# A change to a kernel

A Trainium2 kernel in Tile. Each change is traced through the code before it is run; then its result is given, and at the end why.

## The inputs

From the reference program:

~~~python
D_MODEL = 1024
BATCH = 1
SEQ = 256
DEPTH = 1
CONV_WIDTH = 512
CONV_KERNEL = 31
N_HEADS = 8
QK_NOPE_DIM = 64
QK_ROPE_DIM = 32
V_HEAD_DIM = 64
Q_LORA_RANK = 384
KV_LORA_RANK = 256
ROPE_THETA = 10000.0
Q_BLOCK = 128
QK_HEAD_DIM = QK_NOPE_DIM + QK_ROPE_DIM
MLA_WIDTH = N_HEADS * V_HEAD_DIM
D_FF = 2816
FFN_KERNEL = 3
N_BRANCHES = 2
NORM_EPS = 1e-6
IN_SPLITS = (2 * CONV_WIDTH, Q_LORA_RANK, KV_LORA_RANK, QK_ROPE_DIM, N_BRANCHES * D_MODEL)
D_IN = 2 * CONV_WIDTH + Q_LORA_RANK + KV_LORA_RANK + QK_ROPE_DIM + N_BRANCHES * D_MODEL
DEPTH_2 = 2
CHUNK = 64
RMS_EPS = 1e-6
POOL_WINDOWS = (2, 4, 8, 16)
N_POOL_GROUPS = len(POOL_WINDOWS)
POOL_WIDTH = D_MODEL // 2
POOL_GROUP = POOL_WIDTH // N_POOL_GROUPS
CONV_CH = D_MODEL // 2
CONV_K = 3
MIX_IN0 = POOL_WIDTH + 3 * CONV_CH
HEAD_DIM = 64
N_Q_HEADS = D_MODEL // HEAD_DIM
N_KV_HEADS = 2
Q_PER_KV = N_Q_HEADS // N_KV_HEADS
WINDOW = 128
WINDOW_CHUNKS = -(-WINDOW // CHUNK)
N_BUCKETS = 32
MAX_DISTANCE = 128
def setup_inputs(seed=0):
    out = dict(first_inputs(seed))
    for name, value in second_inputs(seed + 1).items():
        if name != "x":
            out[name + "_2"] = value
    return out
def setup_inputs(seed=0):
    import zlib
    import numpy as np
    out = dict(_drawn_inputs(seed))
    spreads = {}
    factors = {'conv_ln_b': 2.702,
     'q_norm_g': 8.0,
     'kv_norm_g': 3.246,
     'ev_norm_ffn_2': 3.09,
     'od_norm_mix_2': 3.952,
     'od_sinks_2': 64.0,
     'od_b_o_2': 10.242,
     'od_norm_ffn_2': 2.67,
     'final_norm_2': 23.222,
     'od_b_qkv_2': 3.76}
    for name, (base, spread) in spreads.items():
        noise = np.random.default_rng([zlib.crc32(name.encode()), seed]).standard_normal(out[name].shape)
        drawn = base * np.exp(spread * noise) if base else spread * noise
        out[name] = __import__('jax').numpy.asarray(drawn.astype(out[name].dtype))
    for name, factor in factors.items():
        out[name] = (out[name] * factor).astype(out[name].dtype)
    return out
~~~

## The kernel

This version passes the check below. Parts that the changes do not touch are left out, as marked.

~~~python
import math
from collections import deque
from contextlib import ExitStack
import numpy as np
import concourse.bass as bass
import concourse.bacc as bacc
import concourse.tile as tile
from concourse import mybir
from concourse.bass_utils import run_bass_kernel_spmd
F32 = mybir.dt.float32
F32R = mybir.dt.float32r
I32 = mybir.dt.int32
AF = mybir.ActivationFunctionType
ALU = mybir.AluOpType
AX = mybir.AxisListType
PSUM = bass.MemoryType.PSUM
T = 256
D = 1024
KD = 8
FF = 2816
KF = 22
FE = 3584
NE = 8
H1 = 8
EPS = 1e-6
BAND = 384
TWO_PI = 6.283185307179586
# ... lines 28 to 30 left out
NCAP = 128
EARLY = 0
MANUAL = False
N_MORE = 5
LEAD0 = 8
LEAD1 = 13
N_HALF = 5
AHEAD = 3
NBG = 5
PG = 8
HASTE = 300
CONV_FIRST = 15
BRIEF = {"hl", "bias", "xqh", "xql", "K", "Q", "gate", "V", "P", "cy", "csq"}
PLAIN = {("conv_in", 0), ("conv_in", 1)} | {("gates", i) for i in range(PG)}
N_MM = 5
N_RAW = 6
N_PAIR = 26
def _tiles(w, cols, k0=0, kn=None):
    kt = w.shape[0] // 128
    kn = kt if kn is None else kn
    v = w.reshape(kt, 128, w.shape[1])[k0:k0 + kn][:, :, cols]
    return np.ascontiguousarray(v.transpose(1, 0, 2)).reshape(128, -1)
def _span(a, n):
    return np.arange(a, a + n)
def _perm_heads():
    return np.concatenate([np.concatenate([_span(64 * i, 64), _span(64 * (8 + i), 64)]) for i in range(8)])
def _dense_chunks():
    out = []
    def full(name, tag, k, starts, n=256):
        for s in starts:
            out.append((name, tag, _span(s, n), 0, k))
    for a in (0, 512, 256, 768):
        full("w_in", "conv_in", 8, [a])
# ... lines 64 to 67 left out
    for i in range(3):
        out.append(("w_in", "lat", qkv[256 * i:256 * i + 256], 0, 8))
    full("w_in", "gates", 8, [1696 + 256 * i for i in range(EARLY)])
    for half in range(2):
        cols = []
        for h in range(4 * half, 4 * half + 4):
            b = 96 * h
            cols += [_span(b, 96), _span(b + 80, 16), _span(b + 64, 16)]
        out.append(("w_uq", "uq", np.concatenate(cols), 0, 3))
    kn = np.concatenate([_span(128 * h, 64) for h in range(8)])
    vn = kn + 64
    out.append(("w_ukv", "ukv", np.concatenate([kn, vn]), 0, 2))
    full("w_in", "gates", 8, [1696 + 256 * i for i in range(EARLY, 8)])
    full("w_conv_out", "conv_out", 4, [0, 512], 512)
# ... lines 82 to 85 left out
    def down(name, tag):
        for c in range(4):
            for k0, kn in ((0, 8), (8, 8), (16, 6)):
                out.append((name, tag, _span(256 * c, 256), k0, kn))
    down("w_ffn_down", "down1")
    full("ev_w_in_2", "ev_in", 8, [0, 256, 1024, 1536, 1280, 1792, 512, 768])
# ... lines 92 to 95 left out
    down("ev_ffn_down_2", "down2")
    out.append(("od_w_qkv_2", "kv", _span(1024, 256), 0, 8))
    q = _perm_heads()
    for i in range(4):
        out.append(("od_w_qkv_2", "q", q[256 * i:256 * i + 256], 0, 8))
    full("od_w_o_2", "od_out", 8, [0, 256, 512, 768])
    return out
CHUNKS = _dense_chunks()
SIZES = [len(c[2]) * c[4] for c in CHUNKS]
STARTS = np.concatenate([[0], np.cumsum(SIZES)]).astype(np.int64) * 128
_VECS = [
# ... lines 107 to 109 left out
    ("ev_conv_w_2", 12), ("ev_norm_ffn_2", 8), ("od_norm_mix_2", 8), ("b_q", 8), ("b_kv", 2),
    ("od_b_o_2", 8), ("od_norm_ffn_2", 8), ("od_router_2", 64), ("trig", 3), ("count", 64),
]
POFF = {}
NP = 0
# ... lines 115 to 117 left out
def _vec(a):
    a = np.asarray(a)
    a = a.reshape(-1, a.shape[-1])
    r, c = a.shape
    return np.ascontiguousarray(a.reshape(r, c // 128, 128).transpose(2, 1, 0)).reshape(128, -1)
def _trig_columns():
    inv = (1.0 / (np.float32(10000.0) ** (np.arange(0, 32, 2, dtype=np.float32) / np.float32(32)))).astype(np.float32)
    p = np.arange(128)
    freq = inv[p % 16]
    turn = np.where(p < 96, 0.25, np.where(p < 112, 0.5, 0.0)).astype(np.float32)
    phase = (turn.astype(np.float64) * TWO_PI).astype(np.float32)
    return np.stack([freq, turn, phase], 1).astype(np.float32)
def _counts():
    t = np.arange(16, dtype=np.float32) + 1
    rows = [np.float32(1.0) / np.minimum(t, np.float32(w)) for w in (2, 4, 8, 16)]
    return np.broadcast_to(np.concatenate(rows).astype(np.float32), (128, 64))
def _buckets():
    nb, ex = 16, 8
    rel = np.arange(BAND) - 255
    n = np.abs(rel)
    nf = np.maximum(n, 1).astype(np.float32)
    large = ex + (np.log(nf / np.float32(ex)) / np.float32(math.log(128 / ex)) * np.float32(nb - ex)).astype(np.int32)
    large = np.minimum(large, nb - 1)
    b = np.where(rel > 0, nb, 0) + np.where(n < ex, n, large)
    return (np.arange(32)[:, None] == b[None, :]).astype(np.float32)
def _at(j, part):
    if part == 4:
        return 6 * j + 8 if j < 6 else 40
    return part + (6 * j - 2 if j else 0)
def _square_consts():
    i = np.eye(128, dtype=np.float32)
    u = np.triu(np.ones((128, 128), np.float32), 1)
    j = np.broadcast_to(np.arange(128, dtype=np.float32), (128, 128))
    return np.concatenate([i, u, j], 1)
def _layout(a):
# ... lines 153 to 156 left out
    wd = np.empty(int(STARTS[-1]), np.float32)
    for (name, _, cols, k0, kn), s, z in zip(CHUNKS, STARTS, SIZES):
        wd[s:s + 128 * z] = _tiles(g[name], cols, k0, kn).reshape(-1)
    o = np.ascontiguousarray(g["od_w_o_2"][_perm_heads()])
    for i, c in enumerate(CHUNKS):
        if c[1] == "od_out":
            wd[STARTS[i]:STARTS[i + 1]] = _tiles(o, c[2]).reshape(-1)
    we = np.empty((NE, 42, 128, 2048), np.float32)
    for n, base in (("od_exp_gate_2", 0), ("od_exp_up_2", 2)):
        w = g[n].reshape(NE, 2, 4, 128, 7, 512).transpose(0, 4, 1, 3, 2, 5).reshape(NE, 7, 2, 128, 2048)
        for j in range(7):
            we[:, _at(j, base):_at(j, base) + 2] = w[:, j]
    w = g["od_exp_down_2"].reshape(NE, 7, 2, 2, 128, 1024).transpose(0, 1, 2, 4, 3, 5).reshape(NE, 7, 2, 128, 2048)
    for j in range(7):
        we[:, _at(j, 4):_at(j, 4) + 2] = w[:, j]
    g["b_q"] = g["od_b_qkv_2"][:1024][_perm_heads()]
    g["b_kv"] = g["od_b_qkv_2"][1024:]
    g["trig"], g["count"] = _trig_columns(), _counts()
    g["od_router_2"] = np.ascontiguousarray(g["od_router_2"].T)
    pv = np.empty((128, NP), np.float32)
    for n, (s, c) in POFF.items():
        pv[:, s:s + c] = g[n] if n in ("trig", "count") else _vec(g[n])
    return {
        "x_t": np.ascontiguousarray(g["x"][0].reshape(T, 8, 128).transpose(2, 1, 0)).reshape(128, 2048),
# ... lines 181 to 184 left out
        "sinks": g["od_sinks_2"].reshape(1, 16),
        "final": g["final_norm_2"].reshape(1, D),
    }
class Stream:
    def __init__(self, k, srcs, plain):
        self.k, self.srcs, self.plain, self.wide, self.lead = k, srcs, plain, None, LEAD0
        self.loaded = self.split = self.used = 0
        self.halves = [(i, q) for i, (_, n) in enumerate(srcs) for q in range(1 if i in plain else -(-n // 1024))]
        self.raw, self.parts = {}, {}
    def load(self, upto):
        nc = self.k.nc
        while self.loaded < min(upto, len(self.srcs)):
            i = self.loaded
            ap, n = self.srcs[i]
            more = self.wide is not None and (i - self.wide) % (N_RAW + N_MORE) < N_MORE
            t = (self.k.more if more else self.k.raw).tile([128, 2048], F32, name="raw")
            nc.sync.dma_start(t[:, :n], ap)
            self.raw[i] = t
            self.loaded += 1
    def halve(self):
        nc = self.k.nc
        i, q = self.halves[self.split]
        self.split += 1
        self.load(i + 1)
        t, n = self.raw[i], self.srcs[i][1]
        if i in self.plain:
            self.parts[i] = [(t, None, n)]
            return
        n = min(1024, n - 1024 * q)
        hi = self.k.whi.tile([128, 1024], F32R, name="whi")
        lo = self.k.wlo.tile([128, 1024], F32R, name="wlo")
        v = t[:, 1024 * q:1024 * q + n]
        nc.scalar.activation(hi[:, :n], v, AF.Copy)
        nc.vector.tensor_sub(lo[:, :n], v, hi[:, :n].bitcast(F32))
        self.parts.setdefault(i, []).append((hi, lo, n))
    def next(self, kn):
        i = self.used
        self.load(i + self.lead)
        while self.split < len(self.halves) and (self.halves[self.split][0] <= i or self.ahead(i) < AHEAD):
            self.halve()
        self.used += 1
        cols = self.srcs[i][1] // kn
        out = []
        for hi, lo, n in self.parts.pop(i):
            out += [(hi[:, c:c + cols], lo if lo is None else lo[:, c:c + cols]) for c in range(0, n, cols)]
        return out
    def ahead(self, i):
        return sum(len(v) for j, v in self.parts.items() if j > i)
class Act:
    def __init__(self, tiles):
        self.p = tiles
    def __getitem__(self, i):
        return self.p[i // 2][:, i % 2]
class Body:
    def __init__(self, tc, ctx, aps, dbg=None, stop=None):
        self.tc, self.nc, self.ctx, self.a, self.dbg_aps, self.stop = tc, tc.nc, ctx, aps, dbg or {}, stop
        self.bg = deque()
    def dbg(self, name, act, n=128):
        if name in self.dbg_aps:
            for i, t in enumerate(act.p):
                t = t if t.dtype == F32 else t.bitcast(F32)
                self.nc.gpsimd.dma_start(self.dbg_aps[name][:n, 2 * i:2 * i + 2], t[:n])
    def par(self, name, i=0, n=1):
        s, _ = POFF[name]
        return self.vecs[:, s + i:s + i + n]
    def pair(self, name, dt=F32, shape=(128, 2, 256)):
        return (self.bp if name in BRIEF and self.bp else self.pp).tile(list(shape), dt, name=name, tag="pair")
    def act(self, name, n, dt=F32):
        return Act([self.pair(name, dt) for _ in range(n // 2)])
    def parts(self, name, n=8):
        return self.act(name + "h", n, F32R), self.act(name + "l", n, F32R)
    def row(self, name, shape=(128, 256), dt=F32):
        return self.rp.tile(list(shape), dt, name=name, tag="row")
    def small(self, name, n):
        return self.sm.tile([128, n], F32, name=name, tag=f"s{n}")
    def bank(self, shape=(128, 2, 256), name="mm", bufs=N_MM):
        return self.ps.tile(list(shape), F32, name=name, bufs=bufs)
    def aux(self, shape=(128, 2, 256)):
        return self.bank(shape, "aux", 8 - N_MM)
    def run_bg(self, n=1):
        for _ in range(n):
            while self.bg:
                g = self.bg[0]
                if next(g, "end") == "end":
                    self.bg.popleft()
                    continue
                self.bg.rotate(-1)
                break
    def drain_bg(self):
        while self.bg:
            self.run_bg()
    def mm(self, out, a, b, start, stop):
        self.nc.tensor.matmul(out, a, b, start=start, stop=stop, skip_group_check=True)
    def next(self, kn):
        self.w = self.st.next(kn)
    def mm3(self, ps, kn, nf, x, k0=0, first=True, last=True, c0=0):
        for k, (hi, lo) in enumerate(self.w):
            xh, xl = (None, None) if lo is None else (x[0][k0 + k], x[1][k0 + k])
            for f in range(nf):
                cs = slice(c0 + 128 * f, c0 + 128 * f + 128)
                if lo is None:
                    self.mm(ps[:, f], hi[:, cs], x[2][k0 + k], first and k == 0 and f == 0, last and k == kn - 1)
                    continue
                self.mm(ps[:, f], hi[:, cs], xh, first and k == 0 and f == 0, False)
                self.mm(ps[:, f], hi[:, cs], xl, False, False)
                self.mm(ps[:, f], lo[:, cs], xh, False, last and k == kn - 1)
    def dense(self, x, kn=8, c0=0, new=True, k0=0):
        if new:
            self.next(kn)
        ps = self.bank()
        self.mm3(ps, kn, 2, x, k0, c0=c0)
        return ps
    def halve(self, h, l, src, scale=None):
        nc = self.nc
        if scale is None:
            nc.scalar.activation(h, src, AF.Copy)
            nc.vector.tensor_sub(l, src, h.bitcast(F32))
        else:
            nc.scalar.activation(h, src, AF.Identity, scale=scale)
            nc.vector.scalar_tensor_tensor(l, src, scale, h.bitcast(F32), op0=ALU.mult, op1=ALU.subtract)
    def halve_scaled(self, dst, j, src, name):
        for f in range(2):
            self.halve(dst[0][2 * j + f], dst[1][2 * j + f], src[:, f], self.par(name, 2 * j + f))
    def stat(self):
        return {"acc": self.pair("acc"), "n": 0}
    def stat_add(self, s, v):
        nc = self.nc
        if s["n"] == 0:
            nc.scalar.activation(s["acc"], v, AF.Square)
        else:
            sq = self.pair("sq")
            nc.scalar.activation(sq, v, AF.Square)
            nc.vector.tensor_add(s["acc"], s["acc"], sq)
        s["n"] += 1
    def total(self, tiles):
        ps = self.aux()
        for i, t in enumerate(tiles):
            self.mm(ps[:, 0], self.ones, t, i == 0, i == len(tiles) - 1)
        return ps[:, 0]
    def inv_rms(self, name, ps, n):
        r = self.row(name)
        self.nc.scalar.activation(r, ps, AF.Sqrt, scale=1.0 / n, bias=self.eps)
        self.nc.vector.reciprocal(r, r)
        return r
    def stat_rms(self, name, s, n=D):
        return self.inv_rms(name, self.total([s["acc"][:, 0], s["acc"][:, 1]]), n)
    def both(self, t):
        return t[:, None, :].to_broadcast([128, 2, 256])
    def body(self):
        tc, nc, ctx, a = self.tc, self.nc, self.ctx, self.a
        self.n_raw = N_RAW
        pool = lambda n, b, **kw: ctx.enter_context(tc.tile_pool(name=n, bufs=b, **kw))
        self.cp = pool("cp", 1)
        self.raw, self.whi, self.wlo = pool("rawp", self.n_raw), pool("whip", N_HALF), pool("wlop", N_HALF)
        self.sm, self.rp, self.pp = pool("sm", 8), pool("rp", 8), pool("pp", N_PAIR)
        self.brief = ExitStack()
        self.bp = self.brief.enter_context(tc.tile_pool(name="bp", bufs=4 * N_MORE))
        self.ps = pool("psp", 1, space=PSUM)
        self.dram = pool("dramp", 1, space=bass.MemoryType.DRAM)
        if MANUAL:
            ctx.enter_context(tc.manual_schedule())
        else:
            ctx.enter_context(tc.manual_schedule(engines={mybir.EngineType.SP}))
        wd, we = a["w_dense"], a["w_exp"]
        srcs = [(bass.AP(tensor=wd.tensor, offset=wd.offset + int(s), ap=[[z, 128], [1, z]]), z)
                for s, z in zip(STARTS, SIZES)]
        srcs += [(we[e, i], 2048) for e in range(NE) for i in range(42)]
        plain = {i for i, c in enumerate(CHUNKS) if (c[1], sum(d[1] == c[1] for d in CHUNKS[:i])) in PLAIN}
        self.st = Stream(self, srcs, plain)
        self.x = self.act("x", 8)
        self.vecs = self.cp.tile([128, NP], F32, name="vecs")
        nc.scalar.dma_start(self.vecs, a["vecs"])
        for i in range(4):
            nc.sync.dma_start(self.x.p[i], a["x_t"][:, 512 * i:512 * i + 512].rearrange("p (k t) -> p k t", t=T))
        self.sq = self.cp.tile([128, 384], F32, name="squares")
        nc.gpsimd.dma_start(self.sq, a["squares"])
        self.ident, self.upper, self.iota = (self.sq[:, 128 * i:128 * i + 128] for i in range(3))
        self.ones = self.cp.tile([128, 128], F32, name="ones")
        nc.vector.memset(self.ones, 1.0)
        self.eps = self.cp.tile([128, 1], F32, name="eps")
        nc.vector.memset(self.eps, EPS)
        self.st.load(3)
        self.identr = self.cp.tile([128, 128], F32R, name="identr")
        self.first_norm()
        for f in (self.block1, self.ffn1, self.even, self.ffn2, self.odd, self.moe):
            f()
            if self.stop == f.__name__:
                return
    def first_norm(self):
# ... lines 374 to 376 left out
        for f in range(8):
            nc.scalar.activation(xg[f], self.x[f], AF.Identity, scale=self.par("norm1_g", f))
        for p in self.x.p:
            self.stat_add(s, p)
# ... lines 381 to 389 left out
    def trig(self):
        nc = self.nc
        pi = self.row("posi", dt=I32)
        nc.gpsimd.dma_start(pi, self.a["pos"].partition_broadcast(128).rearrange("p a t -> p (a t)"))
        self.tg = self.row("trig")
        ang, n = self.tg, self.row("turns")
        nc.vector.tensor_copy(n, pi)
        nc.vector.tensor_scalar(ang, n, self.par("trig", 0), None, op0=ALU.mult)
        nc.vector.tensor_scalar(n, ang, 1.0 / TWO_PI, self.par("trig", 1), op0=ALU.mult, op1=ALU.add)
        nc.vector.tensor_scalar(n, n, 12582912.0, None, op0=ALU.add)
        nc.vector.tensor_scalar(n, n, -12582912.0, None, op0=ALU.add)
        for c in (C1, C2, C3):
            nc.vector.scalar_tensor_tensor(ang, n, -c, ang, op0=ALU.mult, op1=ALU.add)
        nc.vector.tensor_scalar(ang, ang, self.par("trig", 2), None, op0=ALU.add)
        nc.vector.tensor_scalar(ang, ang, -3.1415925, 3.1415925, op0=ALU.max, op1=ALU.min)
        nc.scalar.activation(ang, ang, AF.Sin)
    def block1(self):
        nc = self.nc
        u = self.cp.tile([128, 4, 286], F32, name="wide")
        self.wide = u
        nc.gpsimd.memset(u[:, :, :15], 0.0)
        nc.gpsimd.memset(u[:, :, 271:], 0.0)
        for i in range(2):
            x = self.xn if i else self.xg
            val, gate, z = self.dense(x), self.dense(x), self.pair("z")
            y = u[:, 2 * i:2 * i + 2, 15:271]
# ... lines 416 to 423 left out
        for i in range(3):
            p = self.dense(self.xn)
            if i < 2:
                nc.scalar.activation(lat.p[i], p, AF.Copy)
            else:
                nc.scalar.activation(lat[4], p[:, 0], AF.Copy)
                nc.vector.tensor_mul(t[64:96, 0], p[64:96, 1], self.tg[64:96])
                nc.vector.tensor_mul(t[64:96, 1], p[96:, 1], self.tg[96:])
# ... lines 432 to 437 left out
        for name, a, b, n in (("q", 0, 3, 384), ("kv", 3, 5, 256)):
            sq = self.act("lsq", 4)
            for k in range(a, b):
                nc.scalar.activation(sq[k - a], lat[k], AF.Square)
# ... lines 442 to 448 left out
        def gate():
            p = self.dense(self.xn)
            nc.scalar.activation(gates.p[self.gate_i], p, AF.Copy)
            self.gate_i += 1
            self.run_bg(NBG)
        for _ in range(EARLY):
            gate()
        cb = self.both(self.tg)
        for half in range(2):
# ... lines 458 to 472 left out
        V = []
# ... lines 474 to 488 left out
        for _ in range(CONV_FIRST):
# ... lines 490 to 492 left out
        for _ in range(EARLY, 8):
# ... lines 494 to 515 left out
    def project(self, y, gname, bias=None):
        s, xn = self.stat(), self.parts("xn")
        for j in range(4):
            self.residual(j, self.dense(y), s, xn, gname, bias)
        self.rstd, self.xn = self.stat_rms("rstd", s), xn
    def residual(self, j, ps, s, xn, gname, bias=None):
        nc = self.nc
        x = self.x.p[j]
        if bias is None:
            nc.vector.tensor_add(x, ps, x)
        else:
            for f in range(2):
                nc.vector.scalar_tensor_tensor(x[:, f], ps[:, f], self.par(bias, 2 * j + f), x[:, f],
                                               op0=ALU.add, op1=ALU.add)
        self.stat_add(s, x)
        if xn is not None:
            self.halve_scaled(xn, j, x, gname)
# ... lines 533 to 549 left out
        sq = self.act("csq", 4)
# ... lines 551 to 563 left out
    def mla(self, V, o):
        nc = self.nc
        scale = 96.0 ** -0.5
        P, PT = {}, {}
# ... lines 568 to 583 left out
        def turn(h):
            ps = self.aux()
            for k in range(2):
                for q in range(2):
                    nc.tensor.transpose(ps[:, k, 128 * q:128 * q + 128], P[h][:, q, 128 * k:128 * k + 128], self.ident)
            t = self.pair("PT")
            nc.scalar.activation(t, ps, AF.Copy)
            PT[h] = t
# ... lines 592 to 608 left out
    def ffn_mul(self, g, u):
        h, l = self.pair("hh", F32R), self.pair("hl", F32R)
        self.nc.vector.tensor_mul(g, g, u)
        self.halve(h, l, g)
        self.hid[0].p.append(h)
        self.hid[1].p.append(l)
    def down(self, done):
        for j in range(4):
            ps = self.bank()
            for k0, kn in ((0, 8), (8, 8), (16, 6)):
                self.next(kn)
                self.mm3(ps, kn, 2, self.hid, k0, k0 == 0, k0 == 16)
            done(j, ps)
# ... lines 622 to 645 left out
        def done(j, ps):
            self.residual(j, ps, s, None, None)
            for f in (2 * j, 2 * j + 1):
                nc.scalar.activation(x2[f], self.x[f], AF.Identity, scale=self.par("norm_f_g", f))
            self.halve_scaled(xn, j, x2.p[j], "ev_norm_mix_2")
            self.stat_add(s2, x2.p[j])
# ... lines 652 to 662 left out
    def even(self):
# ... lines 664 to 669 left out
        ping = [self.cp.tile([128, 272], F32, name=f"ping{i}") for i in range(2)]
# ... lines 671 to 686 left out
                nc.vector.tensor_mul(t[:, :16], d[:, 16:32], self.par("count", 16 * g, 16))
# ... lines 688 to 695 left out
        cs = []
# ... lines 697 to 734 left out
    def bias_table(self):
        nc = self.nc
        oh, rb = self.pair("buckets", shape=(32, BAND)), self.row("relb", (32, 16))
        nc.gpsimd.dma_start(oh, self.a["buckets"])
        nc.gpsimd.dma_start(rb, self.a["rel_bias"])
        ps = self.aux((128, BAND))
        self.mm(ps[:16], rb, oh, True, True)
        t = self.pair("band", shape=(16, BAND))
        nc.scalar.activation(t, ps[:16], AF.Copy)
        self.skew = self.dram.tile([16, 128 * BAND], F32, name="skew")
        nc.gpsimd.dma_start(self.skew.rearrange("h (q r) -> h q r", q=128),
                            t[:, None, :].to_broadcast([16, 128, BAND]))
    def bias_load(self):
        nc = self.nc
        self.bias = Act([self.pair("bias") for _ in range(8)])
        for i, t in enumerate(self.bias.p):
            src = bass.AP(tensor=self.skew.tensor, offset=self.skew.offset + 2 * i * 128 * BAND + 127,
                          ap=[[BAND - 1, 128], [128 * BAND, 2], [1, 256]])
            nc.gpsimd.dma_start(t, src)
            nc.gpsimd.memset(t[:64, :, 192:], -1e30)
            nc.gpsimd.memset(t[64:, :, :64], -1e30)
    def odd(self):
# ... lines 757 to 767 left out
        ps = self.aux((128, 2, 128))
        for b in range(2):
            nc.tensor.transpose(ps[:, b], kv[:, 1, 128 * b:128 * b + 128], self.ident)
        V = self.row("V2", (128, 2, 128))
# ... lines 772 to 775 left out
        live = []
        def step():
            for g in live[::-1]:
                if next(g, "end") == "end":
                    live.remove(g)
# ... lines 781 to 793 left out
        self.more = ctx.enter_context(self.tc.tile_pool(name="more", bufs=N_MORE, reuse_waits="tile"))
        self.st.wide, self.st.lead = self.st.loaded, LEAD1
        s = self.stat()
        self.x0 = [[self.pair("x0", shape=(128, 512)) for _ in range(2)] for _ in range(2)]
        self.xt = [[self.pair("xt", shape=(128, 512)) for _ in range(2)] for _ in range(2)]
# ... lines 799 to 802 left out
        for j in range(4):
            ps = self.dense(o)
            with self.tc.high_priority(offset=HASTE):
# ... lines 806 to 821 left out
                if j == 3:
                    place()
                    S = self.slots(0)
                    xe = self.feats(0, S)
# ... lines 826 to 830 left out
    def attend(self, i, kv, V, o):
        nc = self.nc
        s1, s0 = self.pair("s1"), self.row("s0", (128, 2, 128))
        for g in range(2):
            h, r = 8 * g + i, slice(64 * g, 64 * g + 64)
            ps = self.aux((128, BAND))
            self.mm(ps[:, :256], self.Q[i][r, 128:], kv[r, 0], True, True)
            self.mm(ps[:, 256:], self.Q[i][r, :128], kv[r, 0, :128], True, True)
            nc.vector.scalar_tensor_tensor(s1[:, g], ps[:, :256], 0.125, self.bias[h], op0=ALU.mult, op1=ALU.add)
            nc.vector.scalar_tensor_tensor(s0[:, g], ps[:, 256:], 0.125, self.bias[h][:, 128:], op0=ALU.mult, op1=ALU.add)
        m = self.small("m", 16)
        mx, nm, sm, se = (m[:, 4 * n:4 * n + 4].rearrange("p (b g) -> p b g", b=2) for n in range(4))
        sink = self.sinks[:, None, i::8].to_broadcast([128, 2, 2])
        nc.vector.tensor_reduce(mx[:, 0], s0, axis=AX.X, op=ALU.max)
        nc.vector.tensor_reduce(mx[:, 1], s1, axis=AX.X, op=ALU.max)
        nc.vector.tensor_tensor(mx, mx, sink, op=ALU.max)
        nc.vector.tensor_scalar(nm, mx, -1.0, None, op0=ALU.mult)
        nc.vector.tensor_tensor(se, sink, mx, op=ALU.subtract)
        for b, s in ((0, s0), (1, s1)):
            for g in range(2):
                nc.scalar.activation(s[:, g], s[:, g], AF.Exp, bias=nm[:, b, g:g + 1], accum_out=sm[:, b, g:g + 1])
        nc.scalar.activation(se, se, AF.Exp)
        nc.vector.tensor_add(sm, sm, se)
        nc.vector.reciprocal(sm, sm)
        for b, s in ((0, s0), (1, s1)):
            for g in range(2):
                nc.vector.tensor_scalar(s[:, g], s[:, g], sm[:, b, g:g + 1], None, op0=ALU.mult)
        yield
        pt = []
        for g in range(2):
            ps = self.aux((128, BAND))
            for n, t in enumerate((s0[:, g], s1[:, g, :128], s1[:, g, 128:])):
                nc.tensor.transpose(ps[:, 128 * n:128 * n + 128], t, self.ident)
            pt.append(self.pair("pt", shape=(128, BAND)))
            nc.scalar.activation(pt[g], ps, AF.Copy)
        yield
        ps = self.aux((128, 256))
        for g in range(2):
            r = slice(64 * g, 64 * g + 64)
            self.mm(ps[r], V[:, 0, r], pt[g][:, :256], True, False)
            self.mm(ps[r, 128:], V[:, 1, r], pt[g][:, 256:], False, True)
        self.halve(o[0][i], o[1][i], ps)
    def rank(self, lg):
        nc = self.nc
        sm = lambda n: self.cp.tile([128, 2, NE], F32, name=n)
        l, c, sel = sm("l"), sm("c"), sm("sel")
        oh1, oh2 = self.oh = sm("oh1"), sm("oh2")
        m = self.tops = self.cp.tile([128, 5, 2], F32, name="tops")
        up = lambda t: t[:, :, None].to_broadcast([128, 2, NE])
        io = self.iota[:, None, :NE].to_broadcast([128, 2, NE])
        low = self.low[:, None, :].to_broadcast([128, 2, NE])
        nc.vector.tensor_copy(l, lg)
        def top(oh, mx, at):
            nc.vector.tensor_reduce(mx, l, axis=AX.X, op=ALU.max)
            nc.vector.tensor_tensor(c, l, up(mx), op=ALU.is_equal)
            nc.vector.scalar_tensor_tensor(c, c, -8.0, io, op0=ALU.mult, op1=ALU.add)
            nc.vector.tensor_reduce(at, c, axis=AX.X, op=ALU.min)
            nc.vector.tensor_tensor(oh, low, up(at), op=ALU.is_equal)
        top(oh1, m[:, 0], m[:, 2])
        nc.vector.scalar_tensor_tensor(l, oh1, -3e38, l, op0=ALU.mult, op1=ALU.add)
        top(oh2, m[:, 1], m[:, 2])
        nc.vector.tensor_add(sel, oh1, oh2)
        pc = self.aux((128, 3, NE))
        self.mm(pc[:, 0], self.upper, sel[:, 0], True, True)
        self.mm(pc[:, 1], self.upper, sel[:, 1], True, False)
        self.mm(pc[:, 1], self.ones, sel[:, 0], False, True)
        self.place = sm("place")
        def place():
            nc.vector.scalar_tensor_tensor(self.place, pc[:, :2], 1.0, sel, op0=ALU.add, op1=ALU.mult)
            nc.vector.tensor_scalar(self.place, self.place, -1.0, None, op0=ALU.add)
            self.sel = sel
        return place
    def weigh(self, s):
        nc = self.nc
        oh1, oh2 = self.oh
        m = self.tops
        up = lambda t: t[:, :, None].to_broadcast([128, 2, NE])
        ps = self.aux((128, 2, 2))
        for b in range(2):
            for f in range(2):
                self.mm(ps[:, b], s["acc"][:, f, 128 * b:128 * b + 128], self.ones[:, :2], f == 0, f == 1)
        rs = self.small("rs", 2)
        nc.scalar.activation(rs, ps[:, :, 0], AF.Sqrt, scale=1.0 / D, bias=self.eps)
        nc.vector.reciprocal(rs, rs)
        w1, w2 = m[:, 3], m[:, 4]
        nc.vector.tensor_sub(m[:, 2], m[:, 1], m[:, 0])
        nc.vector.tensor_mul(m[:, 2], m[:, 2], rs)
        nc.scalar.activation(w2, m[:, 2], AF.Exp)
        nc.vector.tensor_scalar(w1, w2, 1.0, None, op0=ALU.add)
        nc.vector.reciprocal(w1, w1)
        nc.vector.tensor_mul(w2, w2, w1)
        self.scal = self.cp.tile([128, 2, NE, 2], F32, name="scal")
# ... lines 923 to 926 left out
    def slots(self, e):
        S = self.row("S", (128, 2, NCAP))
        for b in range(2):
            self.nc.vector.tensor_scalar(S[:, b], self.iota, self.place[:, b, e:e + 1], None, op0=ALU.is_equal)
        return S
    def weights(self, e, S, xe):
        nc = self.nc
        S_t = self.row("St", (128, T), F32R)
        ps = self.aux((128, 258))
        for b in range(2):
            self.mm(ps[:, 256:], S[:, b], self.scal[:, b, e], b == 0, b == 1)
        for b in range(2):
            nc.tensor.transpose(ps[:, 128 * b:128 * b + 128], S[:, b], self.ident)
        cs = self.small("cs", 2)
        nc.vector.tensor_copy(cs, ps[:, 256:])
        nc.scalar.activation(S_t, ps[:, :256], AF.Copy)
        self.ex[e] = {"St": S_t, "cw": cs[:, 0:1], "rs": cs[:, 1:2], "x": xe}
    def feats(self, e, S):
        xe = [[self.pair("xe" + n, F32R, (128, 4, NCAP)) for _ in range(2)] for n in "hl"]
        for i in range(4):
            ps = self.aux((128, 2, NCAP))
            h, ks = i // 2, (2 * i % 4, 2 * i % 4 + 1)
            for k in ks:
                for b in range(2):
                    self.mm(ps[:, k % 2], self.x0[b][h][:, 128 * k:128 * k + 128], S[:, b], b == 0, b == 1)
            for k in ks:
                self.halve(xe[0][h][:, k], xe[1][h][:, k], ps[:, k % 2], self.par("od_norm_ffn_2", 4 * h + k))
        return xe
    def gather(self, e):
        S = self.slots(e)
        yield
        xe = self.feats(e, S)
        yield
        self.weights(e, S, xe)
    def wide_mm(self, ps, x):
        for h in range(2):
            self.next(4)
            for k, (hi, lo) in enumerate(self.w):
                xh, xl = x[0][h][:, k], x[1][h][:, k]
                self.mm(ps, xh, hi, h + k == 0, False)
                self.mm(ps, xl, hi, False, False)
                self.mm(ps, xh, lo, False, h + k == 4)
    def expert(self, e, before):
        nc = self.nc
        x = self.ex[e]
        out = [self.bank((128, 512)) for _ in range(2)]
        def turn(h):
            ps = self.aux((128, 4, NCAP))
            for k in range(4):
                nc.tensor.transpose(ps[:, k], h[:, 128 * k:128 * k + 128], self.ident)
            t = [self.pair("ht" + n, F32R, (128, 4, NCAP)) for n in "hl"]
            self.halve(t[0], t[1], ps)
            return t
        def down(j, t):
            for n in range(2):
                self.next(2)
                for c in range(2):
                    for k, (hi, lo) in enumerate(self.w):
                        f = 2 * n + k
                        hh, hl, cs = t[0][:, f], t[1][:, f], slice(512 * c, 512 * c + 512)
                        self.mm(out[c], hh, hi[:, cs], j + f == 0, False)
                        self.mm(out[c], hl, hi[:, cs], False, False)
                        self.mm(out[c], hh, lo[:, cs], False, j == 6 and f == 3)
        h = None
        for j in range(8):
            if j < 7:
                g = self.bank((128, 512))
                self.wide_mm(g, x["x"])
            if j == 0:
                before()
            if h is not None:
                t = turn(h)
            if j < 7:
                u = self.bank((128, 512))
                self.wide_mm(u, x["x"])
                h = self.pair("h", shape=(128, 512))
                nc.scalar.activation(h, g, AF.Silu, scale=x["rs"])
                nc.vector.scalar_tensor_tensor(h, u, x["rs"], h, op0=ALU.mult, op1=ALU.mult)
            if j:
                down(j - 1, t)
            self.run_bg()
        o = []
        for c in range(2):
            o.append([self.pair("o" + n, F32R, (128, 512)) for n in "hl"])
            self.halve(o[c][0], o[c][1], out[c], x["cw"])
        return x["St"], o, e == 0
    def scatter(self, S_t, o, first):
        for b in range(2):
            for c in range(2):
                ps = self.aux((128, 512))
                st = S_t[:, 128 * b:128 * b + 128]
                self.mm(ps, st, o[c][0], True, False)
                self.mm(ps, st, o[c][1], False, True)
                self.nc.vector.tensor_add(self.xt[b][c], ps, (self.x0 if first else self.xt)[b][c])
    def overflow(self):
        tc, nc = self.tc, self.nc
        pc = self.aux((128, NE))
        for b in range(2):
            self.mm(pc, self.ones, self.sel[:, b], b == 0, b == 1)
        most, top = self.small("most", 1), self.cp.tile([128, 1], I32, name="topi")
        nc.vector.tensor_reduce(most, pc, axis=AX.X, op=ALU.max)
        nc.vector.tensor_copy(top, most)
        late = self.cp.tile([128, 2, NE], F32, name="late")
        nc.vector.tensor_scalar(late, self.place, -float(NCAP), None, op0=ALU.add)
        n = nc.values_load(top[0:1, 0:1], min_val=0, max_val=T, skip_runtime_bounds_check_because="a count of tokens")
        with tc.If(n > NCAP):
            for e in range(NE):
                self.late_expert(e, late)
    def late_expert(self, e, late):
        nc = self.nc
        we = self.a["w_exp"]
        def chunk(i, k):
            t = self.raw.tile([128, 2048], F32, name="raw")
            nc.sync.dma_start(t, we[e, i])
            return t.rearrange("p (k c) -> p k c", k=k)
        S, S_t = self.row("S", (128, 2, NCAP)), self.row("St", (128, T))
        for b in range(2):
            nc.vector.tensor_scalar(S[:, b], self.iota, late[:, b, e:e + 1], None, op0=ALU.is_equal)
        ps = self.aux((128, 258))
        for b in range(2):
            nc.tensor.transpose(ps[:, 128 * b:128 * b + 128], S[:, b], self.ident)
        for b in range(2):
            self.mm(ps[:, 256:], S[:, b], self.scal[:, b, e], b == 0, b == 1)
        nc.scalar.activation(S_t, ps[:, :256], AF.Copy)
        cs = self.small("cs", 2)
        nc.vector.tensor_copy(cs, ps[:, 256:])
        xe = []
        for h in range(2):
            ps = self.aux((128, 4, NCAP))
            xe.append(self.pair("xe", shape=(128, 4, NCAP)))
            for k in range(4):
                for b in range(2):
                    self.mm(ps[:, k], self.x0[b][h][:, 128 * k:128 * k + 128], S[:, b], b == 0, b == 1)
                nc.scalar.activation(xe[h][:, k], ps[:, k], AF.Identity, scale=self.par("od_norm_ffn_2", 4 * h + k))
        ht = []
        for j in range(7):
            gu = []
            for part in range(2):
                ps = self.bank((128, 512))
                for h in range(2):
                    w = chunk(_at(j, 2 * part) + h, 4)
                    for k in range(4):
                        self.mm(ps, xe[h][:, k], w[:, k], h + k == 0, h + k == 4)
                gu.append(ps)
            t = self.pair("h", shape=(128, 512))
            nc.scalar.activation(t, gu[0], AF.Silu, scale=cs[:, 1:2])
            nc.vector.scalar_tensor_tensor(t, gu[1], cs[:, 1:2], t, op0=ALU.mult, op1=ALU.mult)
            ps = self.aux((128, 4, NCAP))
            for k in range(4):
                nc.tensor.transpose(ps[:, k], t[:, 128 * k:128 * k + 128], self.ident)
            ht.append(self.pair("ht", shape=(128, 4, NCAP)))
            nc.scalar.activation(ht[j], ps, AF.Copy)
        ps = [self.bank((128, 512)) for _ in range(2)]
        for f in range(28):
            if f % 2 == 0:
                w = chunk(_at(f // 4, 4) + f // 2 % 2, 2)
            for c in range(2):
                self.mm(ps[c], ht[f // 4][:, f % 4], w[:, f % 2, 512 * c:512 * c + 512], f == 0, f == 27)
        for c in range(2):
            o = self.pair("o", shape=(128, 512))
            nc.scalar.activation(o, ps[c], AF.Copy, scale=cs[:, 0:1])
            for b in range(2):
                py = self.aux((128, 512))
                self.mm(py, S_t[:, 128 * b:128 * b + 128], o, True, True)
                nc.vector.tensor_add(self.xt[b][c], py, self.xt[b][c])
    def moe(self):
        nc = self.nc
        last = None
        for e in range(NE):
            if e + 1 < NE:
                self.bg.append(self.gather(e + 1))
            last_out = last
            last = self.expert(e, lambda: last_out and self.scatter(*last_out))
            self.drain_bg()
        self.scatter(*last)
        self.overflow()
        fin = [self.pair("final", shape=(128, 512)) for _ in range(2)]
        for c in range(2):
            nc.gpsimd.dma_start(fin[c], self.a["final"][:, 512 * c:512 * c + 512].partition_broadcast(128)
                                .rearrange("p a t -> p (a t)"))
        ss = self.small("ss", 4)
        for b in range(2):
            for c in range(2):
                sq = self.pair("sq", shape=(128, 512))
                nc.scalar.activation(sq, self.xt[b][c], AF.Square, accum_out=ss[:, 2 * b + c:2 * b + c + 1])
        r = self.small("r", 2)
        v = ss.rearrange("p (b c) -> p b c", c=2)
        nc.vector.tensor_add(r, v[:, :, 0], v[:, :, 1])
        nc.scalar.activation(r, r, AF.Sqrt, scale=1.0 / D, bias=self.eps)
        nc.vector.reciprocal(r, r)
        for b in range(2):
            for c in range(2):
                y = self.pair("y", shape=(128, 512))
                nc.vector.scalar_tensor_tensor(y, self.xt[b][c], r[:, b:b + 1], fin[c], op0=ALU.mult, op1=ALU.mult)
                nc.sync.dma_start(self.a["out"][0, 128 * b:128 * b + 128, 512 * c:512 * c + 512], y)
def _program(tc, aps, dbg=None, stop=None):
    with ExitStack() as ctx:
        Body(tc, ctx, aps, dbg, stop).body()
def kernel(**inputs):
    arrays = _layout(inputs)
    nc = bacc.Bacc("TRN2", target_bir_lowering=False, num_devices=1)
    aps = {n: nc.dram_tensor(n, v.shape, mybir.dt.from_np(v.dtype), kind="ExternalInput").ap()
           for n, v in arrays.items()}
    aps["out"] = nc.dram_tensor("out", (1, T, D), F32, kind="ExternalOutput").ap()
    with tile.TileContext(nc) as tc:
        _program(tc, aps)
    r = run_bass_kernel_spmd(nc, [arrays], core_ids=[0])
    return r.results[0]["out"]
~~~

## The check

Each version is built for the chip and then run in the instruction-level simulator with its race detector on. The run must end, and the outputs must be finite and agree with the reference within bounds. A version can fail by a data race, a semaphore race, a deadlock, NaN or inf, wrong values, a read of memory that it has not written, or a refusal by the build. The simulator fills memory that was never written with NaN and refuses most reads of bytes that still belong to an earlier tile. Tile gives a tile its slot at its first write; tiles of one tag take their slots in the order in which the code first writes them, while other ready work may be reordered; a deadlock over slots is found when the kernel is built.

## Change 1, to the kernel above

~~~diff
--- before.py
+++ after.py
@@ -217,10 +217,10 @@
         nc.scalar.activation(hi[:, :n], v, AF.Copy)
         nc.vector.tensor_sub(lo[:, :n], v, hi[:, :n].bitcast(F32))
         self.parts.setdefault(i, []).append((hi, lo, n))
-    def next(self, kn):
+    def next(self, kn, held=0):
         i = self.used
         self.load(i + self.lead)
-        while self.split < len(self.halves) and (self.halves[self.split][0] <= i or self.ahead(i) < AHEAD):
+        while self.split < len(self.halves) and (self.halves[self.split][0] <= i or self.ahead(i) < min(AHEAD, N_HALF - 2 - held)):
             self.halve()
         self.used += 1
         cols = self.srcs[i][1] // kn
@@ -275,8 +275,8 @@
             self.run_bg()
     def mm(self, out, a, b, start, stop):
         self.nc.tensor.matmul(out, a, b, start=start, stop=stop, skip_group_check=True)
-    def next(self, kn):
-        self.w = self.st.next(kn)
+    def next(self, kn, held=0):
+        self.w = self.st.next(kn, held)
     def mm3(self, ps, kn, nf, x, k0=0, first=True, last=True, c0=0):
         for k, (hi, lo) in enumerate(self.w):
             xh, xl = (None, None) if lo is None else (x[0][k0 + k], x[1][k0 + k])
@@ -978,15 +978,23 @@
             self.halve(t[0], t[1], ps)
             return t
         def down(j, t):
+            ws = []
             for n in range(2):
-                self.next(2)
+                self.next(2, 2 * n if j == 6 else 0)
+                ws += self.w
+                if j < 6:
+                    for c in range(2):
+                        half(j, t, ws, c, (2 * n, 2 * n + 1))
+            if j == 6:
                 for c in range(2):
-                    for k, (hi, lo) in enumerate(self.w):
-                        f = 2 * n + k
-                        hh, hl, cs = t[0][:, f], t[1][:, f], slice(512 * c, 512 * c + 512)
-                        self.mm(out[c], hh, hi[:, cs], j + f == 0, False)
-                        self.mm(out[c], hl, hi[:, cs], False, False)
-                        self.mm(out[c], hh, lo[:, cs], False, j == 6 and f == 3)
+                    half(j, t, ws, c, range(4))
+        def half(j, t, ws, c, fs):
+            cs = slice(512 * c, 512 * c + 512)
+            for f in fs:
+                hh, hl, (hi, lo) = t[0][:, f], t[1][:, f], ws[f]
+                self.mm(out[c], hh, hi[:, cs], j + f == 0, False)
+                self.mm(out[c], hl, hi[:, cs], False, False)
+                self.mm(out[c], hh, lo[:, cs], False, j == 6 and f == 3)
         h = None
         for j in range(8):
             if j < 7:
@@ -1010,28 +1018,31 @@
             o.append([self.pair("o" + n, F32R, (128, 512)) for n in "hl"])
             self.halve(o[c][0], o[c][1], out[c], x["cw"])
         return x["St"], o, e == 0
-    def scatter(self, S_t, o, first):
-        for b in range(2):
-            for c in range(2):
+    def scatter(self, S_t, o, first, after=lambda b, c: None):
+        for c in range(2):
+            for b in range(2):
                 ps = self.aux((128, 512))
                 st = S_t[:, 128 * b:128 * b + 128]
                 self.mm(ps, st, o[c][0], True, False)
                 self.mm(ps, st, o[c][1], False, True)
                 self.nc.vector.tensor_add(self.xt[b][c], ps, (self.x0 if first else self.xt)[b][c])
-    def overflow(self):
-        tc, nc = self.tc, self.nc
+                after(b, c)
+    def count(self):
+        nc = self.nc
         pc = self.aux((128, NE))
         for b in range(2):
             self.mm(pc, self.ones, self.sel[:, b], b == 0, b == 1)
         most, top = self.small("most", 1), self.cp.tile([128, 1], I32, name="topi")
         nc.vector.tensor_reduce(most, pc, axis=AX.X, op=ALU.max)
         nc.vector.tensor_copy(top, most)
-        late = self.cp.tile([128, 2, NE], F32, name="late")
-        nc.vector.tensor_scalar(late, self.place, -float(NCAP), None, op0=ALU.add)
-        n = nc.values_load(top[0:1, 0:1], min_val=0, max_val=T, skip_runtime_bounds_check_because="a count of tokens")
-        with tc.If(n > NCAP):
+        self.late = self.cp.tile([128, 2, NE], F32, name="late")
+        nc.vector.tensor_scalar(self.late, self.place, -float(NCAP), None, op0=ALU.add)
+        self.most = nc.values_load(top[0:1, 0:1], min_val=0, max_val=T,
+                                   skip_runtime_bounds_check_because="a count of tokens")
+    def overflow(self):
+        with self.tc.If(self.most > NCAP):
             for e in range(NE):
-                self.late_expert(e, late)
+                self.late_expert(e, self.late)
     def late_expert(self, e, late):
         nc = self.nc
         we = self.a["w_exp"]
@@ -1058,7 +1069,7 @@
                 for b in range(2):
                     self.mm(ps[:, k], self.x0[b][h][:, 128 * k:128 * k + 128], S[:, b], b == 0, b == 1)
                 nc.scalar.activation(xe[h][:, k], ps[:, k], AF.Identity, scale=self.par("od_norm_ffn_2", 4 * h + k))
-        ht = []
+        out = [self.bank((128, 512)) for _ in range(2)]
         for j in range(7):
             gu = []
             for part in range(2):
@@ -1074,17 +1085,16 @@
             ps = self.aux((128, 4, NCAP))
             for k in range(4):
                 nc.tensor.transpose(ps[:, k], t[:, 128 * k:128 * k + 128], self.ident)
-            ht.append(self.pair("ht", shape=(128, 4, NCAP)))
-            nc.scalar.activation(ht[j], ps, AF.Copy)
-        ps = [self.bank((128, 512)) for _ in range(2)]
-        for f in range(28):
-            if f % 2 == 0:
-                w = chunk(_at(f // 4, 4) + f // 2 % 2, 2)
-            for c in range(2):
-                self.mm(ps[c], ht[f // 4][:, f % 4], w[:, f % 2, 512 * c:512 * c + 512], f == 0, f == 27)
+            ht = self.pair("ht", shape=(128, 4, NCAP))
+            nc.scalar.activation(ht, ps, AF.Copy)
+            for f in range(4):
+                if f % 2 == 0:
+                    w = chunk(_at(j, 4) + f // 2, 2)
+                for c in range(2):
+                    self.mm(out[c], ht[:, f], w[:, f % 2, 512 * c:512 * c + 512], j + f == 0, j + f == 9)
         for c in range(2):
             o = self.pair("o", shape=(128, 512))
-            nc.scalar.activation(o, ps[c], AF.Copy, scale=cs[:, 0:1])
+            nc.scalar.activation(o, out[c], AF.Copy, scale=cs[:, 0:1])
             for b in range(2):
                 py = self.aux((128, 512))
                 self.mm(py, S_t[:, 128 * b:128 * b + 128], o, True, True)
@@ -1095,20 +1105,23 @@
         for e in range(NE):
             if e + 1 < NE:
                 self.bg.append(self.gather(e + 1))
+            if e == 1:
+                self.count()
             last_out = last
             last = self.expert(e, lambda: last_out and self.scatter(*last_out))
             self.drain_bg()
-        self.scatter(*last)
-        self.overflow()
         fin = [self.pair("final", shape=(128, 512)) for _ in range(2)]
         for c in range(2):
-            nc.gpsimd.dma_start(fin[c], self.a["final"][:, 512 * c:512 * c + 512].partition_broadcast(128)
+            nc.sync.dma_start(fin[c], self.a["final"][:, 512 * c:512 * c + 512].partition_broadcast(128)
                                 .rearrange("p a t -> p (a t)"))
-        ss = self.small("ss", 4)
-        for b in range(2):
-            for c in range(2):
-                sq = self.pair("sq", shape=(128, 512))
-                nc.scalar.activation(sq, self.xt[b][c], AF.Square, accum_out=ss[:, 2 * b + c:2 * b + c + 1])
+        self.overflow()
+        ss, y = self.small("ss", 4), {}
+        def after(b, c):
+            sq = self.pair("sq", shape=(128, 512))
+            nc.scalar.activation(sq, self.xt[b][c], AF.Square, accum_out=ss[:, 2 * b + c:2 * b + c + 1])
+            y[b, c] = self.pair("y", shape=(128, 512))
+            nc.vector.tensor_mul(y[b, c], self.xt[b][c], fin[c])
+        self.scatter(*last, after)
         r = self.small("r", 2)
         v = ss.rearrange("p (b c) -> p b c", c=2)
         nc.vector.tensor_add(r, v[:, :, 0], v[:, :, 1])
@@ -1116,9 +1129,13 @@
         nc.vector.reciprocal(r, r)
         for b in range(2):
             for c in range(2):
-                y = self.pair("y", shape=(128, 512))
-                nc.vector.scalar_tensor_tensor(y, self.xt[b][c], r[:, b:b + 1], fin[c], op0=ALU.mult, op1=ALU.mult)
-                nc.sync.dma_start(self.a["out"][0, 128 * b:128 * b + 128, 512 * c:512 * c + 512], y)
+                t = y[b, c]
+                if c:
+                    nc.scalar.activation(t, t, AF.Copy, scale=r[:, b:b + 1])
+                else:
+                    nc.vector.tensor_scalar(t, t, r[:, b:b + 1], None, op0=ALU.mult)
+                (nc.scalar if c else nc.sync).dma_start(
+                    self.a["out"][0, 128 * b:128 * b + 128, 512 * c:512 * c + 512], t)
 def _program(tc, aps, dbg=None, stop=None):
     with ExitStack() as ctx:
         Body(tc, ctx, aps, dbg, stop).body()
~~~

### Trace

1. The hunks in order.
 - `Stream.next(kn, held=0)`: the split-ahead limit becomes `min(AHEAD, N_HALF - 2 - held)`; touches pools whip/wlop (5 slots each) and rawp/more. `Body.next` forwards `held`.
 - `down`/`half` in `expert`: j < 6 keeps order; j == 6 takes both chunks, then c=0 for f 0..3, then c=1. Banks `out[0]`, `out[1]`.
 - `scatter`: c outer, b inner, callback `after`.
 - `overflow` splits into `count` (aux bank, `topi`, `late`, `values_load`) and the `If`.
 - `late_expert`: `out` banks accumulate per j; one `ht` live.
 - `moe`: `count` at e == 1; `fin` by sync DMA; `overflow` before the last scatter; `after` makes squares and `y`.
 - Final scaling and stores split over Vector/sync and Scalar/scalar queue.

2. Does the new limit alter ordinary calls? N_HALF=5, held=0 gives min(3, 3)=3, the old value. Every caller except the second one at j == 6 behaves as before.

3. Can j == 6 hold more than five halves? Each expert chunk is 2048 columns, two halves. In steady state, after `next` of chunk 40 of an expert: 40 has 2, 41 has 2, 42 has 1, five in all. Second call, held=2, limit min(3, 1)=1: `halves[split]` is (42, 1), 42 > 41, and `ahead(41)` is 1, so nothing is split. The live count stays 5. The next split, 42's second half, is requested in the next expert's `next(4)`, after the matmuls of 40 and 41 are in the code. No slot is wanted by work ahead of its release. For expert 7 no chunk 42 exists and the loop ends on `len(self.halves)`.

4. Raw slots: with LEAD1=13, `next(41)` issues loads through 53. Chunk 42 is now half unsplit, so unreleased raws are 42..53, twelve against 6+5=11 slots. Does load 53 hang? It waits for 42's second half. That split needs chunk 42 (loaded) and an whi/wlo slot freed by expert 0's last down matmuls; none of those sits behind load 53 on SP. The ordinary `next(i)` also issues load i+12 before splitting i+1's second half, so twelve outstanding loads is the regular transient. At e == 1 a `values_load` follows load 53 in the SP order; its value `top` needs only `pc`, `sel`, `ones` and an aux bank, with every earlier aux tile issued by the end of expert 0's pass. The later split of chunk 42 does not need SP's register read either. No cycle among the printed dependencies.

5. Index check in `half`: `cols = 2048 // 2 = 1024`, one entry per half, so `self.w` has 2 entries. For j<6, n=0: ws has 2, f in (0,1); n=1: ws has 4, f in (2,3). For j=6: f 0..3 with 4 entries. `start` at j+f==0 only, once per bank; `stop` at j=6, f=3. Each `out[c]` is its own 2 KiB bank, and the Trainium skill says a starting matmul clears bits across its whole bank, so neither accumulation clears the other's. `half` is defined before `down` is called. Sums keep the same terms.

6. `count` at e == 1: who writes `sel` and `place` first? `place()` in `odd` at j == 3 writes `self.place` and sets `self.sel`, before `moe`. `late` and `topi` are single cp tiles of unchanged size; `late` is now kept on self. `most` takes tag s1. `self.most` is set before `overflow` reads it, and no printed line writes another register in between.

7. `overflow` before the last scatter. Is `xt` written by then? Expert 1's `before` scatters expert 0 with `first=True`, writing all four from x0; expert 7's `before` scatters expert 6. So late experts add to initialised tiles, and the last scatter adds expert 7 afterwards. Addition order changes only rounding.

8. Slots across the `If`: expert 7's `St` (row) and four `o` pairs stay live, as do x0 (4), xt (4), fin (2): 14 of 26 pairs. Inside, `xe` 2, `h`, `ht`, `o`: room, helped by `ht` no longer being kept seven deep. Rows: one `St` kept, S and St from the other 7; slots come from whichever are free, so long-lived tiles do not block the rotation. Closed by count.

9. `late_expert` PSUM: `out` is allocated before `gu` but gets its banks at first write, after the two gate/up banks of j=0. Live at most 2 + 2, one spare of 5. Start j+f==0; stop j+f==9, reached only at j=6, f=3. Chunk index `_at(j, 4) + f // 2` equals the removed `_at(f // 4, 4) + f // 2 % 2`. `w` is loaded at f=0 and f=2. `ht` is written before its matmuls. `out[c]` does not shadow anything else in this function. Values hold on either branch.

10. `scatter` with `after`: call `self.scatter(*last, after)` supplies S_t, o, first, after; other calls take the default. In the loop, `tensor_add` writes `xt[b][c]`, then Square writes column 2b+c of `ss` and `tensor_mul` reads xt and `fin[c]`. All four columns and all four `y` are written before `r` reads `ss`. `fin` is written by a sync DMA whose source is a broadcast fp32 view with no cast, transpose or accumulation, which the Trainium skill leaves open to the hardware descriptor path. Dependencies on `fin` are tracked by tile.

11. Pairs in the tail: xt 4, o 4, fin 2, y 4, sq at most 4: 18 of 26.

12. Final scaling: `activation(..., AF.Copy, scale=r[:, b:b + 1])` has the same operand form as the passing `late_expert` line with `scale=cs[:, 0:1]`; the Trainium skill allows scale as a per-partition pointer. In place on one tile, element to element. `xt*fin*r` regroups the product only. Stores go to disjoint column halves of `out`, and each waits on its own tile through the tracked dependency, so two queues need no mutual order.

13. The pool close and slot lines inside `odd` are partly left out; nothing above rests on them beyond `wide`, `lead` and `more`, which are printed.

14. Weighing: no fault was followed to failure. The riskiest new access is the mid-stream `values_load` behind an SP load that waits for a raw slot; it closes because `split` of chunk 42 and `top` both depend only on work issued earlier. Next is the row and pair tiles kept across the `If`, closed by the counts in step 8. The forecast is a pass, with some doubt left for how the builder places the early register loads.

Verdict before the run: it passes the check (chance of passing: 80 in 100).

### Result

The version deadlocked.

~~~text
DeadlockException: Deadlock detected!
Tile S_17016 (needed by I-17015, BassTileConditionalBlock from kernel.py::1043) is waiting for a slot of tag 'row' of pool 'rp' (bufs=8); only 1 of that tag's slots is held (by St_15345), but this control-flow block can't start until as many are free as its body uses.
If the tiles on a line above must be live at the same time, raise bufs= for their tag or give some of them another tag.
  line 1148, in kernel: with tile.TileContext(nc) as tc:
~~~

## Trying a fix

The message says the conditional block of `overflow` needs more of `rp`'s 8 `row` slots than the 7 left beside `St_15345`; `S_17016` is the body's waiting tile. `late_expert` asks for S and St in each of 8 experts: 16 tiles rotating over 8 slots. Moving `self.overflow()` before `self.scatter(*last, after)` keeps expert 7's St across the block. Step 8 counted tiles live together, not the body's demand. The same slip likely awaits `pair`: `xe`, `h`, `ht` and `o` make 18 tiles per expert, 144 in all, while four `o` and two `fin` now join `x0` and `xt` in staying live. A repair can bound the body's demand. Sharing two rows and five pairs among all late experts does that, without more space or the old order.

~~~diff
--- before.py
+++ after.py
@@ -1042,7 +1042,11 @@
     def overflow(self):
         with self.tc.If(self.most > NCAP):
+            tiles = (self.row("S", (128, 2, NCAP)), self.row("St", (128, T)),
+                     [self.pair("xe", shape=(128, 4, NCAP)) for _ in range(2)],
+                     self.pair("h", shape=(128, 512)), self.pair("ht", shape=(128, 4, NCAP)),
+                     self.pair("o", shape=(128, 512)))
             for e in range(NE):
-                self.late_expert(e, self.late)
-    def late_expert(self, e, late):
+                self.late_expert(e, self.late, tiles)
+    def late_expert(self, e, late, tiles):
         nc = self.nc
         we = self.a["w_exp"]
@@ -1051,5 +1055,5 @@
             nc.sync.dma_start(t, we[e, i])
             return t.rearrange("p (k c) -> p k c", k=k)
-        S, S_t = self.row("S", (128, 2, NCAP)), self.row("St", (128, T))
+        S, S_t, xe, t, ht, o = tiles
         for b in range(2):
             nc.vector.tensor_scalar(S[:, b], self.iota, late[:, b, e:e + 1], None, op0=ALU.is_equal)
@@ -1062,8 +1066,6 @@
         cs = self.small("cs", 2)
         nc.vector.tensor_copy(cs, ps[:, 256:])
-        xe = []
         for h in range(2):
             ps = self.aux((128, 4, NCAP))
-            xe.append(self.pair("xe", shape=(128, 4, NCAP)))
             for k in range(4):
                 for b in range(2):
@@ -1080,5 +1082,4 @@
                         self.mm(ps, xe[h][:, k], w[:, k], h + k == 0, h + k == 4)
                 gu.append(ps)
-            t = self.pair("h", shape=(128, 512))
             nc.scalar.activation(t, gu[0], AF.Silu, scale=cs[:, 1:2])
             nc.vector.scalar_tensor_tensor(t, gu[1], cs[:, 1:2], t, op0=ALU.mult, op1=ALU.mult)
@@ -1086,5 +1087,4 @@
             for k in range(4):
                 nc.tensor.transpose(ps[:, k], t[:, 128 * k:128 * k + 128], self.ident)
-            ht = self.pair("ht", shape=(128, 4, NCAP))
             nc.scalar.activation(ht, ps, AF.Copy)
             for f in range(4):
@@ -1094,5 +1094,4 @@
                     self.mm(out[c], ht[:, f], w[:, f % 2, 512 * c:512 * c + 512], j + f == 0, j + f == 9)
         for c in range(2):
-            o = self.pair("o", shape=(128, 512))
             nc.scalar.activation(o, out[c], AF.Copy, scale=cs[:, 0:1])
             for b in range(2):
~~~

The body now asks for two rows beside one held St, and five pairs beside 14 held, so 3 of 8 and 19 of 26 slots suffice. Reuse adds only tracked waits of each write for the preceding reads; values and space stay the same. PSUM, raw and `s2` demand are unchanged, with no held tile of theirs visible across the block. A later fault from the early register load remains possible, but a pass is more likely. Chance of passing: 83 in 100.

The patched version passed the check.

The run shows that bounding the body's `row` and `pair` demand together cures the deadlock that the message reports for `row`; the patched version was not run on a chip. The `pair` hunks were not run alone, and a shortage of `pair` remains a guess. The patch keeps the change's order; what it gives up is overlap between late experts, and between the steps over `j` and the two output halves of one expert, whose writes now wait for the previous reads. For `row`, a repair need not bound the body's demand: a separate tag for the held `St`, which was not tried, would leave the body its eight rows, where space allows; whether `pair` would then suffice is not shown.

## Why change 1 failed

The rule comes from the message: a control-flow block "can't start until as many are free as its body uses", counted per tag. Seven free `row` slots were too few, and the kernel before the change was built with eight, so the body uses all eight. How the builder arrives at that from the 16 tiles named is not printed.

What closes the cycle is the order of the code. The last reader of expert 7's `St` is `scatter`, which follows the block. Its `aux` banks share a tag with the block's and are first written after them, so the block waits for a release that waits for the block. Before the change `self.scatter(*last)` stood first, so every row tile had its last reader ahead.

On a chip. The build stops while the instructions are being ordered, so no program exists and nothing reaches a chip.

The trace in hindsight. Step 8 is wrong: "slots come from whichever are free, so long-lived tiles do not block the rotation. Closed by count." It found the exact holder, then assumed that slots inside an `If` are handed out one by one as in straight code, although the block is scheduled as one unit.

The same step counts its 14 held pairs rightly, but its "room" rests on the same assumption; a shortage of `pair` is not shown. The passing kernel's block also named 144 pairs and was built with the eight `x0` and `xt` tiles held, so the number of tiles named is not by itself the demand that the builder counts. Step 14 repeats the error where it says that the tiles kept across the `If` are "closed by the counts in step 8".

Step 7's finding that `xt` is initialised stands. The patched version still has the early `values_load` of step 4, so that suspicion rightly closed.

To carry over. When a change leaves a tile held across a Tile control-flow block, or raises what the block's body uses, list by tag the tiles held across the block that its body does not itself use, and compare the slots that they leave with what the whole body uses of that tag, since the block starts only when that many slots are there for it. A body that rotates through more tiles than the tag has slots may use them all.
